# A change to a kernel

A Trainium2 kernel in raw Bass. Each change is traced through the code before it is run; then its result is given, and at the end why.

## The inputs

From the reference program:

~~~python
D_MODEL = 1024
BATCH = 1
SEQ = 256
DEPTH = 2
M_HEADS = 4
M_QK = 64
M_V = 128
M_WIDTH = M_HEADS * M_V
CONV_W = 4
A_HEADS = 8
A_HEAD_DIM = 64
A_WIDTH = A_HEADS * A_HEAD_DIM
Q_RANK = 256
KV_RANK = 128
IDX_HEADS = 8
IDX_DIM = 64
TOPK_MAX = 256
R_HEADS = 4
R_QK = 128
R_V = 128
R_WIDTH = R_HEADS * R_V
CHUNK = 128
Q_BLOCK = 128
N_BUCKETS = 32
MAX_DISTANCE = 128
ROPE_BASE = 10000.0
EPS = 1e-6
D_FF = -(((-8 * D_MODEL) // 3) // 256) * 256
IN_SPLITS = (M_HEADS * M_QK, M_HEADS * M_QK, M_WIDTH, M_HEADS, M_HEADS, M_WIDTH,
             Q_RANK, IDX_DIM, IDX_HEADS, KV_RANK,
             R_HEADS * R_QK, R_HEADS * R_QK, R_WIDTH, R_WIDTH,
             D_MODEL, D_MODEL, D_MODEL)
D_IN = sum(IN_SPLITS)
DEPTH_2 = 1
F32 = jnp.float32
PLE_DIM = 256
A_WIDTH_2 = A_HEADS * A_HEAD_DIM
MOBA_BLOCK = 256
MOBA_TOPK = 3
MOBA_QCHUNK = 16
SSD_D_INNER = D_MODEL
SSD_HEAD_DIM = 64
SSD_HEADS = SSD_D_INNER // SSD_HEAD_DIM
SSD_GROUPS = 2
SSD_D_STATE = 128
SSD_CONV = 4
def setup_inputs(seed=0):
    out = dict(first_inputs(seed))
    for name, value in second_inputs(seed + 1).items():
        if name != "x":
            out[name + "_2"] = value
    return out
def setup_inputs(seed=0):
    import zlib
    import numpy as np
    out = dict(_drawn_inputs(seed))
    spreads = {}
    factors = {'m_ibias': 64.0,
     'm_norm_g': 2.814,
     'a_kvnorm_g': 2.682,
     'd_skip_2': 9.285,
     'ssd_norm_g_2': 3.303,
     'b_rg_2': 14.205,
     'b_re_2': 19.499,
     'final_norm_g_2': 8.099,
     'conv_b_2': 2.892,
     'ffn_norm_g_2': 3.348}
    for name, (base, spread) in spreads.items():
        noise = np.random.default_rng([zlib.crc32(name.encode()), seed]).standard_normal(out[name].shape)
        drawn = base * np.exp(spread * noise) if base else spread * noise
        out[name] = jnp.asarray(drawn.astype(out[name].dtype))
    for name, factor in factors.items():
        out[name] = (out[name] * factor).astype(out[name].dtype)
    return out
~~~

## The kernel

This version passes the check below. Parts that the changes do not touch are left out, as marked.

~~~python
import math
from contextlib import ExitStack, contextmanager
import numpy as np
import concourse.bass as bass
from concourse import mybir
F32 = mybir.dt.float32
F32R = mybir.dt.float32r
ALU = mybir.AluOpType
ACT = mybir.ActivationFunctionType
AX = mybir.AxisListType
P = 128
SEQ = 256
TT = SEQ // P
D = 1024
# ... lines 15 to 18 left out
QC = 512
# ... lines 20 to 24 left out
TOPK = 64
# ... lines 26 to 37 left out
C_ID, C_MASK, C_QMASK, C_RET = 0, 128, 384, 512
# ... lines 39 to 41 left out
(S_N1, S_N2, S_NS, S_CW, S_CB, S_DTB, S_AL, S_DS, S_BR, S_SW, S_G1, S_END) = (
# ... lines 43 to 45 left out
        self.sem, self.reg, self.n = sem, 0, 0
# ... lines 47 to 51 left out
class Chain(Count):
    def __init__(self, sem, eng):
        super().__init__(sem)
        self.eng = eng
    def __call__(self, ins):
        ins.then_inc(self.sem, 1)
        self.eng.wait_ge(self.sem, self.up())
@contextmanager
def repeat(eng, name, trips, counts, per):
    with eng.Fori(0, trips) as i:
        saved = [(c, c.reg, c.n) for c in counts]
        for k, c in enumerate(counts):
# ... lines 64 to 69 left out
def program(nc, stream, const, small_in, x_in, onehot, relb, scratch, alibi, gains, p_in, out, per):
    ctx = ExitStack()
    with ctx:
        def sb(name, shape, dt=F32):
            return ctx.enter_context(nc.sbuf_tensor(name, shape, dt))
        def sem(name):
            return ctx.enter_context(nc.semaphore(name))
        raw = sb("raw", [P, RING, QK * QC])
        w_hi = sb("w_hi", [P, RING, QK * QC], F32R)
        w_lo = sb("w_lo", [P, RING, QK * QC], F32R)
        cst = sb("cst", [P, C_END])
        ident = cst[:, C_ID:C_ID + P]
# ... lines 82 to 86 left out
        small = sb("small", [P, L_END])
        x = sb("x", [P, TT, D])
        hT = sb("hT", [P, 2, KT, SEQ], F32R)
        xn = sb("xn", [P, TT, D])
        bias = sb("bias", [P, HEADS_A, WIN])
        mixT = sb("mixT", [P, 3, 2, 4, SEQ], F32R)
        heT = mixT[:, 0].rearrange("p a k t -> p (a k t)")[:, 0:2 * QK * SEQ].rearrange("p (a k t) -> p a k t", a=2, k=QK)
        logits = sb("logits", [P, HEADS_A, WIN])
        gates = sb("gates", [P, 2, TT, D])
# ... lines 96 to 101 stand in the diff
        rows2 = sb("rows2", [16, 2, SEQ])
        def ar(at, *shape):
            n = int(np.prod(shape))
            v = arena[:, at:at + n]
            if len(shape) == 2:
                return v.rearrange("p (a b) -> p a b", b=shape[1])
            if len(shape) == 3:
                return v.rearrange("p (a b c) -> p a b c", b=shape[1], c=shape[2])
            if len(shape) == 4:
                return v.rearrange("p (a b c d) -> p a b c d", b=shape[1], c=shape[2], d=shape[3])
            return v
# ... lines 113 to 117 left out
        gbuf, he = ar(0, TT, GLU), ar(TT * GLU, TT, GLU)
        K1 = 1024
        mqk_tok = ar(0, TT, 512)
        qkT = ar(0, 4, SEQ)
        conv_in = ar(K1, 4, SEQ + 3)
        m_out = ar(K1, TT, 4, 129)
        mv = ar(2 * K1 + 16, TT, 4, 129)
        sm = ar(3 * K1 + 64, TT, 512)
        A0 = 4 * K1 + 64
        rq = ar(A0, TT, 512)
        r_out = ar(A0, TT, 512)
        rk = ar(A0 + K1, TT, 512)
        rv = ar(A0 + 2 * K1, TT, 512)
        rg = ar(A0 + 3 * K1, TT, 512)
# ... lines 132 to 138 stand in the diff
        tmpy = mo
        qlatA = ar(0, 4, SEQ)
        qlatB = ar(A0 + K1, 4, SEQ)
        def qlat(h):
            return (qlatA if h < 4 else qlatB)[:, h % 4, :]
        bank = [ctx.enter_context(nc.psum_tensor(f"bank{i}", [P, 512], F32)) for i in range(8)]
        LIN, TR, AB = bank[0:2], bank[2:4], bank[4:8]
# ... lines 146 to 156 left out
        s_ad = sem("mix_read")
        s_var = sem("var_ready")
        s_std = sem("std_ready")
        s_rs = sem("rms_ready")
# ... lines 161 to 167 stand in the diff
        s_bf, s_bd = sem("bias_full"), sem("bias_read")
        s_exp = sem("exp_done")
        s_act = sem("act_out")
        s_x = sem("x_ready")
        s_g = sem("glu_gate")
        s_sm = sem("small_in")
        s_alibi = sem("alibi_in")
        s_cst = sem("const_in")
# ... lines 176 to 182 stand in the diff
        @block.sync
        def _(sp):
            sp.dma_start(x[:], x_in.rearrange("(t p) d -> p t d", p=P)).then_inc(s_cst, 16)
            sp.dma_start(cst[:], const).then_inc(s_cst, 16)
            sp.dma_start(relb_sb, relb).then_inc(s_cst, 16)
            sp.dma_start(onehot_sb, onehot).then_inc(s_cst, 16)
            sp.dma_start(small[:], small_in[0]).then_inc(s_sm, 16)
# ... lines 190 to 214 left out
        tok = [ar(0, TT, 512), ar(K1, TT, 512)]
        yb = ar(0, TT, D)
        conv2 = ar(2 * K1, 4, SEQ + 3)
        xbcT = [ar(3 * K1 + 16 + i * K1, 4, SEQ) for i in range(3)]
        xs = ar(6 * K1 + 16, TT, D)
        xdt = ar(8 * K1 + 16, TT, D)
        qkT2 = ar(10 * K1 + 16, 2, 4, SEQ)
        v2 = ar(12 * K1 + 16, TT, 512)
        cb = ar(13 * K1 + 16, 2, WIN)
# ... lines 224 to 229 left out
        tmpg2 = [ar(0, TT, 512), ar(K1, TT, 512)]
# ... lines 231 to 254 left out
        def _(pe):
            lo, tr, ab = Count(s_lo), Count(s_td), Count(s_ad)
            la, ld, nx, rot = Count(s_la), Count(s_ld), Count(s_nx), Count(s_rot)
            counts = [lo, tr, ab, la, ld, nx, rot]
# ... lines 259 to 264 left out
            def claim(b, reader):
# ... lines 266 to 268 left out
                c = la if reader == "act" else ld
                c.up()
                free[b] = (c, c.n)
            def product(lhs, nk, reader, between=None, feed=None, fed=False, each=None):
                if feed and not fed:
                    transposed(feed[0], KT // 2)
                for k0 in range(0, nk, QK):
# ... lines 276 to 281 left out
                    hi, lw = quarter()
# ... lines 283 to 313 left out
            def scores(b, at, k, q):
                pe.matmul(b[:, at:at + SEQ], k[:, 0:P], q, start=True, stop=True, skip_group_check=True)
                return pe.matmul(b[:, at + SEQ:at + WIN], k[:, P:SEQ], q[:, P:SEQ], start=True, stop=True,
                                 skip_group_check=True)
            def weighted(b, at, n, w, v):
                pe.matmul(b[:, at:at + n], w[:, 0:P], v(0), start=True, stop=True, skip_group_check=True)
                pe.matmul(b[:, at + n:at + 2 * n], w[:, P:SEQ], v(0), start=True, stop=False, skip_group_check=True)
                return pe.matmul(b[:, at + n:at + 2 * n], w[:, SEQ:WIN], v(1), start=False, stop=True,
                                 skip_group_check=True)
# ... lines 323 to 326 left out
            def layer(l):
# ... lines 328 to 330 left out
                def qk_by_feature():
                    pe.wait_ge(s_la, la.back(2))
                    transposed(lambda t, k: mqk_tok[:, t, k * P:(k + 1) * P], 4)
                product(hT, KT, "act", between=qk_by_feature)
                def small_by_feature():
                    pe.wait_ge(s_nx, nx.up())
# ... lines 337 to 339 left out
                for i in range(2):
                    hi, lw = quarter()
                    for f in range(4):
                        if f % 2 == 0:
                            claim(f // 2, "act")
                        for k in range(QK):
                            for n, (w, a) in enumerate(((hi, 0), (lw, 0), (hi, 1))):
                                mm = pe.matmul(LIN[f // 2][:, (f % 2) * SEQ:(f % 2 + 1) * SEQ], w[:, k, f * P:(f + 1) * P],
                                               cqT[:, a, k, :], start=(k == 0 and n == 0), stop=(k == QK - 1 and n == 2),
                                               skip_group_check=True)
# ... lines 350 to 352 left out
                def gate_rows():
                    pe.wait_ge(s_nx, nx.up())
# ... lines 355 to 361 left out
                for g in range(8):
# ... lines 363 to 365 left out
                    pe.matmul(b[:, P:WIN], qT[r, 1, g // 2, P:SEQ], kidxT[r, :], start=True, stop=True,
                              skip_group_check=True).then_inc(s_ab, 1)
                def gate_columns():
                    pe.wait_ge(s_nx, nx.up())
# ... lines 370 to 375 left out
                def rotated(src):
                    def turn():
                        pe.wait_ge(s_rot, rot.up())
# ... lines 379 to 399 left out
                pe.wait_ge(s_ad, ab.back(0))
                uk = small[:, L_UK:L_UK + 512].rearrange("p (a c) -> p a c", a=4)
                for j in range(4):
                    b = ab_bank()
                    r = slice(64 * (j % 2), 64 * (j % 2) + 64)
                    for i in range(2):
                        pair = 2 * (j // 2) + i
                        mm = pe.matmul(b[:, i * SEQ:(i + 1) * SEQ], uk[r, pair, :], qT[r, 0, pair, :], start=True, stop=True,
                                       skip_group_check=True)
                    mm.then_inc(s_ab, 1)
                def r_scores(h):
                    scores(ab_bank(), 0, rqT[:, 1, h, :], rqT[:, 0, h, :]).then_inc(s_ab, 1)
                    return ab.back(0)
# ... lines 413 to 420 left out
                pe.wait_ge(s_ad, ab.back(0))
                for h in range(HEADS_A):
                    b = ab_bank()
                    pe.matmul(b[:, 0:P], qlat(h)[:, 0:P], ckvT[:, 0:P], start=True, stop=True, skip_group_check=True)
                    pe.matmul(b[:, P:WIN], qlat(h)[:, P:SEQ], ckvT, start=True, stop=True,
                              skip_group_check=True).then_inc(s_ab, 1)
                def m_by_feature():
                    pe.wait_ge(s_nx, nx.up())
                    transposed(lambda t, k: m_out[:, t, k, 0:P], 4)
                def r_by_feature():
                    pe.wait_ge(s_nx, nx.up())
# ... lines 432 to 445 left out
                pe.wait_ge(s_ad, ab.back(0))
# ... lines 447 to 453 left out
                with repeat(pe, "ff_pe", FF_GROUPS - 1, counts, per):
# ... lines 455 to 459 left out
            def next_nx():
                pe.wait_ge(s_nx, nx.up())
# ... lines 462 to 464 left out
            def attention(latent):
                held = []
                def turned(h):
                    b = tr_bank()
                    for i in range(3):
                        mm = pe.transpose(b[:, i * P:(i + 1) * P], logits[:, h, i * P:(i + 1) * P], ident)
                    mm.then_inc(s_tr, 1)
                def value(h):
# ... lines 473 to 483 left out
                    pe.matmul(o, v[0], p[:, 0:SEQ], start=True, stop=False, skip_group_check=True)
                    mm = pe.matmul(o[:, P:SEQ], v[1], p[:, SEQ:WIN], start=False, stop=True, skip_group_check=True)
# ... lines 486 to 495 left out
                def out():
# ... lines 497 to 499 left out
                    uv = small[:, L_UV:L_UV + 512]
                    pe.wait_ge(s_ad, ab.back(0))
                    for j in range(2):
                        b = ab_bank()
                        for h in range(4 * j, 4 * j + 4):
                            mm = pe.matmul(b[64 * (h % 2):64 * (h % 2) + 64, (h // 2 % 2) * SEQ:(h // 2 % 2 + 1) * SEQ],
                                           uv[:, 64 * h:64 * h + 64], qlat(h), start=True, stop=True,
                                           skip_group_check=True)
                        mm.then_inc(s_ab, 1)
# ... lines 509 to 518 stand in the diff
                for k in range(QK):
                    for t in range(TT):
                        mm = pe.transpose(b[:, k * SEQ + t * P:k * SEQ + (t + 1) * P], he[:, t, k * P:(k + 1) * P], ident)
                mm.then_inc(s_tr, 1)
            def group():
                product(hT, KT, "dve")
            def down():
                pe.wait_ge(s_td, tr.back(0))
                for n in range(2):
                    hi, lw = quarter()
                    for t in range(TT):
                        for k in range(QK):
                            for a, w in ((0, hi), (1, hi), (0, lw)):
                                mm = pe.matmul(AB[2 * t + n][:, :], heT[:, a, k, t * P:(t + 1) * P], w[:, k, :],
                                               start=False, stop=True, skip_group_check=True)
                    mm.then_inc(s_used, 1)
            def small_product(c0, n):
                b = ab_bank()
                w = sw[:].rearrange("p a (k n) -> p a k n", k=KT)
                for t in range(TT):
                    for k in range(KT):
                        for i, (a, wa) in enumerate(((0, 0), (1, 0), (0, 1))):
                            mm = pe.matmul(b[:, t * n:(t + 1) * n], hT[:, a, k, t * P:(t + 1) * P], w[:, wa, k, c0:c0 + n],
                                           start=(k == 0 and i == 0), stop=(k == KT - 1 and i == 2), skip_group_check=True)
                mm.then_inc(s_ab, 1)
            def second():
                pe.wait_ge(s_x, xr.up())
                product(hT, KT, "act", feed=(x_cols, lambda: pe.wait_ge(s_x, xr.up())))
                pe.wait_ge(s_nx, nx.up())
                small_product(0, 16)
                def token_tiles(i):
                    def turn():
                        pe.wait_ge(s_la, la.back(2))
# ... lines 552 to 558 left out
                def decay_rows():
                    pe.wait_ge(s_nx, nx.up())
                    b = tr_bank()
                    for t in range(TT):
                        mm = pe.transpose(b[0:16, t * P:(t + 1) * P], da[:, t, :], ident)
                    mm.then_inc(s_tr, 1)
                def decay_columns():
                    pe.wait_ge(s_nx, nx.up())
                    b = tr_bank()
                    for t in range(TT):
                        mm = pe.matmul(b[:, t * 16:(t + 1) * 16], rows2[:, 1, t * P:(t + 1) * P], ident[0:16, 0:16], start=True,
                                       stop=True, skip_group_check=True)
# ... lines 571 to 574 left out
                for t in range(TT):
                    for i in range(2):
                        b = tr_bank()
                        for k in range(4):
                            mm = pe.transpose(b[:, k * P:(k + 1) * P], xbcT[i][:, k, t * P:(t + 1) * P], ident)
# ... lines 580 to 583 left out
                for h in range(HEADS_A):
# ... lines 585 to 587 left out
                    pe.matmul(b[:, 0:P], q[:, 0:P], k[:, 0:P], start=True, stop=True, skip_group_check=True)
                    pe.matmul(b[:, P:WIN], q[:, P:SEQ], k, start=True, stop=True, skip_group_check=True).then_inc(s_ab, 1)
                for g in range(4):
                    for h in range(4 * g, 4 * g + 4):
                        pe.matmul(ab_bank()[:, 0:SEQ], ident[0:16, h:h + 1].to_broadcast([16, P]), rows2[:, 1, :], start=True,
# ... lines 593 to 595 left out
                    if g == 0:
                        pe.wait_ge(s_nx, nx.up())
                    for h in range(4 * g, 4 * g + 4):
                        pe.wait_ge(s_pp, pp.up())
# ... lines 600 to 605 left out
                pe.wait_ge(s_ad, ab.back(0))
                product(mixT[:, 2], 4, "dve")
                product(mixT[:, 2], 4, "dve")
                pe.wait_ge(s_nx, nx.up())
# ... lines 610 to 626 left out
                with repeat(pe, "moe_pe", EXPERTS - 1, counts, per):
# ... lines 628 to 640 left out
            acts, pp, xr = Count(s_act), Count(s_pp), Count(s_x)
            counts += [acts, xr]
# ... lines 643 to 646 left out
            with repeat(pe, "layers_pe", LAYERS, counts, per) as l:
# ... lines 648 to 650 left out
            second()
        @block.scalar
        def _(act):
            hi = Count(s_hi)
            used, lin, tr, ab, raws = Count(s_used), Count(s_lin), Count(s_tr), Count(s_ab), [Count(s) for s in s_raw]
            var, arg, ad, rs, la, smc, pos = (Count(s_var), Count(s_arg), Count(s_ad), Count(s_rs), Count(s_la),
                                             Count(s_sm), Count(s_used))
            own = Chain(s_ch_a, act)
            smc.n = -16
            counts = [hi, used, lin, tr, ab, *raws, var, arg, ad, rs, la, smc, pos, own]
            def high():
                if hi.n >= TOTAL_Q:
                    return
                s = hi.n % RING
                act.wait_ge(s_raw[s], raws[s].up(16))
                if hi.n >= RING:
                    act.wait_ge(s_used, used.up())
                hi.n += 1
                act.activation(w_hi[:, s, :], raw[:, s, :], ACT.Copy).then_inc(s_hi, 1)
            def unit(n, read=None, first=None, mid=None, feed=None, fed=False, early=None):
# ... lines 671 to 687 left out
                if read is None:
                    for _ in range(n - made):
                        high()
                    pos.up(n)
                    lin.up()
# ... lines 693 to 697 left out
                act.wait_ge(s_lin, lin.up())
                read(0).then_inc(s_la, 1)
                act.wait_ge(s_used, pos.up(n))
                read(1).then_inc(s_la, 1)
                high()
            def roots(n, at=0):
                act.wait_ge(s_var, var.up())
                act.activation(tiny[:, 16:16 + n], tiny[:, at:at + n], ACT.Sqrt).then_inc(s_std, 1)
            def split(dst, nk, gain=None, start=0):
                for k0 in range(start, start + nk, 2):
# ... lines 708 to 711 left out
                    else:
                        for k in range(2):
                            i = act.activation(dst[:, 0, k0 + k, :], b[:, k * SEQ:(k + 1) * SEQ], ACT.Copy,
                                               scale=small[:, gain + k0 + k:gain + k0 + k + 1])
                        i.then_inc(s_th, 1)
            def exp(dst, src, scale=1.0, func=ACT.Exp):
                act.wait_ge(s_arg, arg.up())
                act.activation(dst, src, func, scale=scale).then_inc(s_exp, 1)
            def x_root():
                roots(2)
                act.wait_ge(s_rs, rs.up())
# ... lines 723 to 726 left out
            def layer(l):
                act.wait_ge(s_sm, smc.up(32))
# ... lines 729 to 733 left out
                act.wait_ge(s_arg, arg.up())
# ... lines 735 to 751 left out
                ad.up(8)
# ... lines 753 to 755 left out
                def decays():
                    for h in range(4):
                        act.wait_ge(s_ad, ad.up(1))
                        act.activation(wexp[:, h % SLOTS], wexp[:, h % SLOTS], ACT.Exp).then_inc(s_exp, 1)
                gate(0, 0, first=decays)
                ad.up(8)
                gate(0, 1, mid=lambda: roots(8))
                ad.up(4 + 8)
                gate(1, 0, mid=lambda: roots(8))
                ad.up(8)
# ... lines 766 to 779 left out
            def attend_latent():
# ... lines 781 to 783 left out
                for j in range(2):
                    act.wait_ge(s_ab, ab.up())
                    dst = mixT[:, 2, 0, 2 * j:2 * j + 2, :].rearrange("p k t -> p (k t)")
                    act.activation(dst, AB[ad.n % 4][:, :], ACT.Copy).then_inc(s_th, 1)
                    ad.up()
            def glu(first=None, feed=None):
# ... lines 790 to 797 left out
                act.wait_ge(s_lin, lin.up())
                act.activation(gbuf[:, 0, :], LIN[0][:, 0:GLU], ACT.Silu, scale=inv(0)).then_inc(s_g, 1)
                act.wait_ge(s_used, pos.up(4))
# ... lines 801 to 805 left out
            def feed_forward(name, groups, l):
                glu(first=x_root, feed=L_N2)
                act.dma_start(small[:], small_in[l + 1]).then_inc(s_sm, 16)
                act.dma_start(gain1, gains[0]).then_inc(s_sm, 16)
                with repeat(act, name, groups - 1, counts, per):
# ... lines 811 to 814 left out
                    pos.up(2)
# ... lines 816 to 818 left out
                pos.up(2)
            def second():
                act.wait_ge(s_sm, smc.up(32))
                act.dma_start(bflat, alibi).then_inc(s_alibi, 16)
                act.activation(sw[:, 0, :], small[:, S_SW:S_G1], ACT.Copy).then_inc(s_sw, 1)
                act.wait_ge(s_arg, arg.up())
                def by_token(i):
                    return lambda t: copy(tok[i][:, t, :], t)
                def silu_conv(i):
                    act.wait_ge(s_arg, arg.up())
                    v = xbcT[i].rearrange("p a t -> p (a t)")
                    act.activation(v, v, ACT.Silu).then_inc(s_act, 1)
                def dt_logs():
                    exp(tn(464, 32), tn(432, 32), -1.0)
                    exp(tn(528, 32), tn(496, 32), 1.0, ACT.Ln)
                    act.activation(tiny[:, 720:736], small[:, S_AL:S_AL + 16], ACT.Exp).then_inc(s_exp, 1)
# ... lines 835 to 843 left out
                ad.up(1 + 2 + HEADS_A)
# ... lines 845 to 849 left out
                for g in range(4):
                    for h in range(4 * g, 4 * g + 4):
                        act.wait_ge(s_ad, ad.up())
                        act.activation(wexp[:, h % SLOTS], wexp[:, h % SLOTS], ACT.Exp).then_inc(s_ex2, 1)
                    ad.up()
# ... lines 855 to 857 left out
                for j in range(2):
                    act.wait_ge(s_pv, LAYERS * HEADS_A + SSD_HEADS + 4 * (j + 1))
                    dst = mixT[:, 2, 0, 2 * j:2 * j + 2, :].rearrange("p k t -> p (k t)")
                    act.activation(dst, AB[ad.n % 4][:, :], ACT.Copy).then_inc(s_th, 1)
                    ad.up()
# ... lines 863 to 873 left out
                ad.up()
# ... lines 875 to 877 left out
                with repeat(act, "moe_act", EXPERTS - 1, counts, per):
                    for _ in range(2):
# ... lines 880 to 883 left out
                        pos.up(2)
# ... lines 885 to 888 left out
                pos.up(2)
# ... lines 890 to 892 left out
                pos.up(2)
# ... lines 894 to 897 left out
            for _ in range(RING):
                high()
            with repeat(act, "layers_act", LAYERS, counts, per) as l:
                layer(l)
            second()
# ... lines 903 to 908 stand in the diff
                    pool.wait_ge(s_hi, r * RING + (i + 1))
                    nc.gpsimd.tensor_tensor(w_lo[:, i, :], raw[:, i, :], w_hi[:, i, :].bitcast(F32),
                                            ALU.subtract).then_inc(s_lo, 1)
        @block.vector
        def _(dve):
            lin, pos, tr, th, ab, ad, std, exps, la, ld, g, pv, xr = (
                Count(s_lin), Count(s_used), Count(s_tr), Count(s_th), Count(s_ab), Count(s_ad), Count(s_std),
                Count(s_exp), Count(s_la), Count(s_ld), Count(s_g), Count(s_pv), Count(s_x))
            smc, rs = Count(s_sm), Count(s_rs)
            own = Chain(s_ch_d, dve)
            smc.n = -16
            counts = [lin, pos, tr, th, ab, ad, std, exps, la, ld, g, pv, smc, rs, own]
            def unit(n, read=None):
                v = lin.up()
                if read is None:
                    pos.up(n)
# ... lines 925 to 927 left out
                dve.wait_ge(s_used, pos.up(n))
                read(1)
            def col(at, i=0):
                return small[:, at + i:at + i + 1]
# ... lines 932 to 951 left out
            def x_stats(gain):
# ... lines 953 to 956 left out
                dve.wait_ge(s_rs, rs.up())
            def split(dst, nk, gain=None, start=0):
                for k0 in range(start, start + nk, 2):
# ... lines 960 to 962 left out
                    for k in range(2):
                        hi = dst[:, 0, k0 + k, :].bitcast(F32)
                        bk = b[:, k * SEQ:(k + 1) * SEQ]
                        if gain is None:
                            i = dve.tensor_tensor(dst[:, 1, k0 + k, :], bk, hi, ALU.subtract)
                        else:
                            i = dve.scalar_tensor_tensor(dst[:, 1, k0 + k, :], bk, col(gain, k0 + k), hi, ALU.mult, ALU.subtract)
# ... lines 970 to 973 left out
            def ab_bank():
                ad.up()
                dve.wait_ge(s_ab, ab.up())
                return AB[(ad.n - 1) % 4]
# ... lines 978 to 991 left out
            def small_norms():
                dve.wait_ge(s_la, la.up(2))
# ... lines 994 to 1000 left out
                for t in range(TT):
                    i = dve.tensor_scalar(sm[:, t, 256:320], sm[:, t, 256:320], tc(52, t), None, ALU.subtract)
# ... lines 1003 to 1007 left out
                for t in range(TT):
                    dve.tensor_scalar(sm[:, t, 0:256], sm[:, t, 0:256], tc(32, t), None, ALU.mult)
                    dve.scalar_tensor_tensor(sm[:, t, 384:512], sm[:, t, 384:512], tc(34, t), small[:, L_KV:L_KV + P],
# ... lines 1011 to 1013 left out
                i.then_inc(s_nx, 1)
# ... lines 1015 to 1019 left out
            def gate_logs():
# ... lines 1021 to 1026 left out
                dve.tensor_tensor(gif[:, :, 4:8], fx, tn(144, TT, 4), ALU.subtract).then_inc(s_nx, 1)
# ... lines 1028 to 1038 left out
            def gate_rows():
# ... lines 1040 to 1047 left out
                dve.tensor_tensor(rows[:, 3, :], rows[:, 1, :], rows[:, 4, :], ALU.add).then_inc(s_nx, 1)
            def index_scores():
                for h in range(8):
# ... lines 1051 to 1054 left out
                    dve.wait_ge(s_ad, ad.back(0))
# ... lines 1056 to 1059 left out
            def take(n):
                for _ in range(n):
                    for i, c in ((0, slice(0, P)), (1, slice(P, WIN))):
                        if i == 0:
                            dve.memset(tc(1001), 0.0)
                        j = dve.max(lflat[:, 2 * WIN + 8 * i:2 * WIN + 8 * i + 8], work[:, c])
                    own(j)
                    for i, c in ((0, slice(0, P)), (1, slice(P, WIN))):
                        if i == 0:
                            dve.memset(tc(1002), 0.0)
                        j = dve.match_replace(work[:, c], lflat[:, 2 * WIN + 8 * i:2 * WIN + 8 * i + 8], work[:, c], TAKEN)
                    own(j)
            def rotate(*which):
                cos4 = cosv.unsqueeze(2).broadcast_to([P, TT, 4, 64])
                sin4 = sinv.unsqueeze(2).broadcast_to([P, TT, 4, 64])
                for src, at, copied in which:
                    dve.wait_ge(s_la, la.up(copied))
# ... lines 1077 to 1119 left out
            def head_norm(o, gate):
                sq = xflat[:, 0:1024].rearrange("p (t h d) -> p t h d", t=TT, h=4)
                mean, var, r = tn(56, TT, 4), tn(0, TT, 4), tn(32, TT, 4)
                own(dve.tensor_reduce(mean, o, AX.X, ALU.add))
                own(dve.tensor_scalar(mean, mean, 1.0 / P, None, ALU.mult))
                own(dve.tensor_tensor(o, o, spread(mean), ALU.subtract))
                own(dve.tensor_tensor(sq, o, o, ALU.mult))
                own(dve.tensor_reduce(var, sq, AX.X, ALU.add))
                own(dve.tensor_scalar(var, var, 1.0 / P, None, ALU.mult))
                rstd(8)
                own(dve.tensor_tensor(o, o, spread(r), ALU.mult))
                dve.tensor_tensor(o, o, heads(gate), ALU.mult).then_inc(s_nx, 1)
# ... lines 1132 to 1137 left out
            def less_maximum():
                for t, v, n in score_parts:
                    i = dve.tensor_tensor(v, v, row[:, t, :].unsqueeze(2).broadcast_to([P, HEADS_A, n]), ALU.subtract)
                i.then_inc(s_arg, 1)
            def over_sum():
# ... lines 1143 to 1145 left out
                i.then_inc(s_nx, 1)
# ... lines 1147 to 1152 left out
            def attend_latent():
                def latent(j):
                    dve.wait_ge(s_pv, pv.back(HEADS_A - 2 - 2 * j if j == 3 else 1))
                    ad.up()
                    dve.tensor_copy(two_heads(j), AB[(ad.n - 1) % 4][:, :]).then_inc(s_ad, 1)
# ... lines 1158 to 1166 left out
                for j in range(2):
                    dve.wait_ge(s_th, th.up())
                    ab.up()
                    ad.up()
                    dst = mixT[:, 2, 1, 2 * j:2 * j + 2, :].rearrange("p k t -> p (k t)")
                    hi = mixT[:, 2, 0, 2 * j:2 * j + 2, :].rearrange("p k t -> p (k t)").bitcast(F32)
                    dve.tensor_tensor(dst, AB[(ad.n - 1) % 4][:, :], hi, ALU.subtract).then_inc(s_ad, 1)
            def two_heads(j):
                return (qlatA if j < 2 else qlatB)[:, 2 * (j % 2):2 * (j % 2) + 2, :].rearrange("p a t -> p (a t)")
            def branch(g, n, first=False, last=False):
                def read(t):
# ... lines 1178 to 1185 left out
                    if last and t == 1:
                        i.then_inc(s_nx, 1)
                return read
            def residual(n):
                def read(t):
# ... lines 1191 to 1193 left out
                    if t == 1:
                        dve.memset(tc(1003), 0.0).then_inc(s_nx, 1)
                return read
            def glu(scale=None):
                lin.up()
                for t in range(TT):
                    dve.wait_ge(s_g, g.up())
                    if t == 1:
                        pos.up(4)
# ... lines 1203 to 1206 left out
            def hidden_low():
                dve.wait_ge(s_th, th.up())
                tr.up()
                b = TR[(tr.n - 1) % 2]
                dve.tensor_tensor(heT[:, 1].rearrange("p k t -> p (k t)"), b[:, :],
                                  heT[:, 0].rearrange("p k t -> p (k t)").bitcast(F32), ALU.subtract).then_inc(s_td, 1)
# ... lines 1213 to 1219 stand in the diff
                glu()
                with repeat(dve, name, groups - 1, counts, per):
                    hidden_low()
                    glu()
                    pos.up(2)
                hidden_low()
                dve.wait_ge(s_used, pos.up(2))
                x_back()
            def layer(l):
                dve.wait_ge(s_sm, smc.up(32))
                x_stats(L_N1)
                small_norms()
                dve.wait_ge(s_la, la.up(2))
# ... lines 1233 to 1245 left out
                index_scores()
                rotate((rk, 1024, 6))
                b = tr_bank()
                dve.tensor_copy(tiny[:, 184:192], b[:, 8:16]).then_inc(s_arg, 1)
# ... lines 1250 to 1256 stand in the diff
                        b = tr_bank()
                        dve.tensor_copy(dst[:, 2 * j:2 * j + 2, :].rearrange("p a t -> p (a t)"), b[:, :]).then_inc(s_td, 1)
                decay_args()
                dve.wait_ge(s_b, 64)
                dve.wait_ge(s_ad, ad.back(0))
                own(dve.tensor_tensor(logits[:], bias[:], keep.unsqueeze(1).broadcast_to([P, HEADS_A, WIN]), ALU.add))
                mlstm()
                dve.wait_ge(s_ad, ad.back(0))
# ... lines 1265 to 1269 left out
                dve.wait_ge(s_la, la.up(4))
# ... lines 1271 to 1276 left out
                dve.wait_ge(s_ad, ad.back(0))
                dve.wait_ge(s_la, la.up(2))
# ... lines 1279 to 1283 left out
                dve.wait_ge(s_ad, ad.back(0))
# ... lines 1285 to 1288 left out
                dve.wait_ge(s_la, la.up(8))
# ... lines 1290 to 1299 left out
                dve.wait_ge(s_la, la.up(4))
# ... lines 1301 to 1315 left out
            def route():
# ... lines 1317 to 1320 left out
                for t in range(TT):
                    i = dve.scalar_tensor_tensor(lg[:, t, :], b[:, 20 * t:20 * t + 20], tc(X_INV, t),
                                                 small[:, S_BR:S_BR + 20], ALU.mult, ALU.add)
                i.then_inc(s_ad, 1)
                dve.wait_ge(s_ad, ad.back(0))
# ... lines 1326 to 1329 left out
                dve.tensor_tensor(gp, lg[:, :, 0:4], m1.broadcast_to(four), ALU.subtract).then_inc(s_arg, 1)
# ... lines 1331 to 1343 left out
                dve.tensor_tensor(tn(952, TT, 4), m2.broadcast_to(four), m1.broadcast_to(four), ALU.subtract).then_inc(s_arg, 1)
# ... lines 1345 to 1356 left out
                own(dve.tensor_tensor(comb.rearrange("p t (g j) -> p t g j", g=4), og.unsqueeze(3).broadcast_to([P, TT, 4, 4]),
                                      cig.unsqueeze(2).broadcast_to([P, TT, 4, 4]), ALU.mult))
            def second():
                dve.wait_ge(s_sm, smc.up(32))
                g = small[:, S_N1:S_N1 + KT]
# ... lines 1362 to 1367 stand in the diff
                    i = dve.tensor_tensor(xn[:, t, :], x[:, t, :], gain1, ALU.mult)
                own(i)
                split(hT, QK, S_N1, KT // 2 + QK)
                rstd(2)
# ... lines 1372 to 1376 left out
                own(dve.tensor_tensor(tiny[:, 0:2], tiny[:, 0:2], first_inv, ALU.mult))
                own(dve.tensor_tensor(tiny[:, 0:2], tiny[:, 0:2], first_inv, ALU.mult))
                rstd(2)
                dve.tensor_tensor(tiny[:, X_INV:X_INV + 2], tiny[:, 32:34], first_inv, ALU.mult).then_inc(s_rs, 1)
# ... lines 1381 to 1388 stand in the diff
                for t in range(TT):
                    i = dve.scalar_tensor_tensor(f[:, t, :], b[:, 16 * t:16 * t + 16], tc(X_INV, t),
                                                 small[:, S_DTB:S_DTB + 16], ALU.mult, ALU.add)
                i.then_inc(s_ad, 1)
                dve.wait_ge(s_ad, ad.back(0))
# ... lines 1394 to 1398 left out
                dve.tensor_tensor(da, dt, tiny[:, 720:736].unsqueeze(1).broadcast_to([P, TT, 16]), ALU.mult).then_inc(s_nx, 1)
# ... lines 1400 to 1421 left out
                dve.tensor_tensor_scan(rows2[:, 1, :], ones[:], rows2[:, 0, :], 0.0, ALU.mult, ALU.add).then_inc(s_nx, 1)
# ... lines 1423 to 1437 left out
                dve.wait_ge(s_ad, ad.back(0))
                def by_head(v):
                    return v.rearrange("p t (h d) -> p t h d", h=SSD_HEADS)
                def gate_z(i):
                    dve.wait_ge(s_ad, ad.back(0))
# ... lines 1443 to 1449 left out
                dve.wait_ge(s_la, la.up(2 * 8))
                for g in range(4):
                    for h in range(4 * g, 4 * g + 4):
                        b = ab_bank()
                        if h >= SLOTS:
                            dve.wait_ge(s_pp, h - SLOTS + 1)
                        dve.scalar_tensor_tensor(wexp[:, h % SLOTS, 0:SEQ], b[:, 0:SEQ], cs[:, 0, h:h + 1], mask,
                                                 ALU.subtract, ALU.add)
                        dve.scalar_tensor_tensor(wexp[:, h % SLOTS, SEQ:WIN], b[:, P:SEQ], cs[:, 1, h:h + 1], mask[:, 0:P],
                                                 ALU.subtract, ALU.add).then_inc(s_ad, 1)
                    if g == 0:
                        skip = small[:, S_DS:S_DS + 16].unsqueeze(1).broadcast_to([P, TT, 16])
                        dve.tensor_tensor(by_head(yb), by_head(xs), over(skip), ALU.mult)
                        dve.tensor_tensor(by_head(xdt), by_head(xs), over(dt), ALU.mult).then_inc(s_nx, 1)
                    for h in range(4 * g, 4 * g + 4):
                        dve.wait_ge(s_ex2, h + 1)
                        dve.tensor_tensor(prob[:, h % SLOTS], wexp[:, h % SLOTS], cb[:, h // 8, :], ALU.mult).then_inc(s_pp, 1)
# ... lines 1467 to 1477 left out
                    ad.up()
                    yv = by_head(yb)[:, :, 4 * g:4 * g + 4, :]
                    src = AB[(ad.n - 1) % 4][:, :].rearrange("p (h t d) -> p t h d", h=4, t=TT)
# ... lines 1481 to 1485 left out
                for j in range(2):
                    dve.wait_ge(s_th, th.up())
                    ad.up()
                    dst = mixT[:, 2, 1, 2 * j:2 * j + 2, :].rearrange("p k t -> p (k t)")
                    hi = mixT[:, 2, 0, 2 * j:2 * j + 2, :].rearrange("p k t -> p (k t)").bitcast(F32)
                    dve.tensor_tensor(dst, AB[(ad.n - 1) % 4][:, :], hi, ALU.subtract).then_inc(s_ad, 1)
# ... lines 1492 to 1497 left out
                i.then_inc(s_nx, 1)
                dve.wait_ge(s_la, la.up(2 * 4))
# ... lines 1500 to 1514 left out
                with repeat(dve, "moe_dve", EXPERTS - 1, counts, per) as e:
                    for i in range(2):
                        hidden_low()
                        glu(lambda t: comb[:, t, bass.ds(e + i, 1)])
                        pos.up(2)
                hidden_low()
                glu(lambda t: comb[:, t, EXPERTS - 1:EXPERTS])
                pos.up(2)
                hidden_low()
                dve.wait_ge(s_used, pos.up(2))
                x_back()
                split(hT, KT)
                dve.wait_ge(s_la, la.up(4))
                for n in range(2):
                    for t in range(TT):
                        cols = slice(n * 512, (n + 1) * 512)
                        dve.wait_ge(s_la, la.up())
                        own(dve.tensor_tensor(ple[:, t, cols], ple[:, t, cols], tmpg2[n][:, t, :], ALU.mult))
                        own(dve.tensor_tensor(x[:, t, cols], x[:, t, cols], ple[:, t, cols], ALU.add))
                        own(squares(x[:, t, cols], xn[:, t, cols], D, 2 * n + t))
                own(dve.tensor_tensor(tiny[:, 0:2], tiny[:, 0:2], tiny[:, 2:4], ALU.add))
                dve.wait_ge(s_sm, smc.up(32))
                rstd(2)
                for t in range(TT):
                    dve.scalar_tensor_tensor(xn[:, t, :], x[:, t, :], tc(32, t), gain2, ALU.mult, ALU.mult).then_inc(s_x, 1)
            dve.wait_ge(s_cst, 64)
            dve.wait_ge(s_z, 1)
            for i in range(TT):
                dve.wait_ge(s_bf, i + 1)
                dve.tensor_copy(windows[:, i * WIN:(i + 1) * WIN], bank[i][0:HEADS_A, 0:WIN]).then_inc(s_bd, 1)
            for _ in range(2):
                dve.memset(tiny[:, 1000:1001], 0.0).then_inc(s_x, 1)
                dve.wait_ge(s_x, xr.up())
            with repeat(dve, "layers_dve", LAYERS, counts + [xr], per) as l:
                layer(l)
            second()
def split_rows(w):
    k, n = w.shape
    q = w.reshape(k // (QK * P), QK, P, n // QC, QC).transpose(3, 0, 2, 1, 4)
    return q.reshape(-1, P, QK * QC)
# ... lines 1555 to 1564 left out
def layer_stream(a, l):
# ... lines 1566 to 1568 left out
    small = np.concatenate([cq, kidx, widx, mi, mf, np.zeros((D, 48), np.float32), ckv], 1)
    p = {n: a[n][l] for n in ("p_m", "p_a", "p_r")}
    pr = split_rows(p["p_r"])
    parts = [split_rows(small), split_rows(np.concatenate([mq, mk], 1)), split_rows(mv), split_rows(rq),
# ... lines 1573 to 1585 left out
def second_params(a):
# ... lines 1587 to 1589 left out
    sw = np.concatenate([dtw, a["w_rg_2"][0], a["w_re_2"][0]], 1).reshape(KT, P, 36).transpose(1, 0, 2).reshape(P, 8 * 36)
    return np.concatenate([columns(a["mix_norm_g_2"][0]), columns(a["ffn_norm_g_2"][0]), columns(a["ssd_norm_g_2"][0]), cw,
                           columns(a["conv_b_2"][0]), rep(a["dt_bias_2"][0]), rep(a["a_log_2"][0]), rep(a["d_skip_2"][0]),
                           rep(a["b_rg_2"][0]), rep(a["b_re_2"][0]), sw, columns(a["final_norm_g"])], 1)
def alibi_bias():
    i = np.arange(P)
    out = np.zeros((P, HEADS_A, WIN), np.float32)
# ... lines 1597 to 1610 left out
def constants():
    f = np.float32
    i = np.arange(P)
    pos = np.arange(SEQ)
    mask = np.where(pos[None, :] >= i[:, None], 0, -BIG).astype(f)
    qmask = np.where(i[None, :] <= i[:, None], 0, -BIG).astype(f)
    lg = np.log1p(-np.exp2(-5.0 - np.arange(4)))
    diff = pos[None, :] - i[:, None]
    ret = [np.where(diff >= 0, np.exp(np.maximum(diff, 0) * g) * P ** -0.5, 0).astype(f) for g in lg]
    ang = pos.astype(f)[:, None] * (f(10000.0) ** (-np.linspace(0, 1, 64).astype(f)))[None, :]
# ... lines 1621 to 1623 left out
    onehot = np.zeros((BUCKETS, TT, WIN), f)
# ... lines 1625 to 1631 left out
def kernel(**a):
# ... lines 1633 to 1642 left out
    arrays = {
        "stream": np.concatenate(quarters),
        "const": const,
        "small_in": np.stack([layer_params(a, l) for l in range(LAYERS)]
                             + [np.concatenate([second, np.zeros((P, L_END - S_END), np.float32)], 1)]),
# ... lines 1648 to 1664 left out
~~~

## The check

Each version is built for the chip and then run in the instruction-level simulator with its race detector on. The run must end, and the outputs must be finite and agree with the reference within bounds. A version can fail by a data race, a semaphore race, a deadlock, NaN or inf, wrong values, a read of memory that it has not written, or a refusal by the build. The simulator fills memory that was never written with NaN and refuses most reads of bytes that still belong to an earlier tile. The race detector takes semaphore waits and drains, with what follows from them, as order. Queue order serves between TensorE's matmuls and transposes, except in the row-tile case below; on another engine it does not order a compute instruction's write after an earlier compute instruction's read, whatever the distance. It also counts as data races, when nothing orders them, two engines on one PSUM bank and 32-partition quadrant, reads included; two matmuls from different row tiles of one tiling mode into one bank and quadrant; and two Pool instructions in which different Q7 cores both read or both write the same 16 partitions, the cores being counted from each operand's start partition. A wait on an engine's compute instruction covers its earlier compute instructions. Most reads of SBUF or PSUM bytes last written under another tensor's name are refused, padding included.

## Change 1, to the kernel above

~~~diff
--- before.py
+++ after.py
@@ -96,6 +96,7 @@
         arena = sb("arena", [P, 14 * 1024 + 64])
         tiny = sb("tiny", [P, 1024])
         ones = sb("ones", [16, SEQ])
+        zeros = sb("zeros", [16, P], F32R)
         wexp = sb("wexp", [P, SLOTS, WIN])
         prob = sb("prob", [P, SLOTS, WIN])
         sw = sb("sw", [P, 2, 8 * 36], F32R)
@@ -132,7 +133,6 @@
         mo = ar(A0 + 4 * K1, TT, 512)
         qT = ar(A0 + 5 * K1, 2, 4, SEQ)
         rqT = ar(A0 + 7 * K1, 2, 4, SEQ)
-        rot = ar(A0 + 9 * K1, TT, 4, 64)
         kidxT = ar(A0 + 9 * K1 + 512, SEQ)
         ckvT = ar(A0 + 9 * K1 + 768, SEQ)
         conv_out = qkT
@@ -161,7 +161,7 @@
         s_nx = sem("normed")
         s_arg = sem("exp_arg")
         s_ex2 = sem("decay_exp")
-        s_pp = sem("pool_probs")
+        s_pp = sem("head_weights")
         s_sw = sem("small_weights_hi")
         s_rot = sem("rotated")
         s_pv = sem("values_summed")
@@ -176,7 +176,6 @@
         s_b = sem("bias_moved")
         s_ch_d = sem("dve_chain")
         s_ch_a = sem("act_chain")
-        s_ch_p = sem("pool_chain")
         s_out = sem("out_written")
         s_z = sem("cleared")
         block = ctx.enter_context(nc.Block())
@@ -509,10 +508,9 @@
                 return step, out
             def seed():
                 pe.wait_ge(s_ad, ab.back(0))
-                for t in range(TT):
-                    for n in range(2):
-                        pe.matmul(AB[2 * t + n][:, :], ident, x[:, t, n * 512:(n + 1) * 512], start=True, stop=False,
-                                  skip_group_check=True)
+                for b in AB:
+                    pe.matmul(b[:, :], zeros[:], zeros[:, 0:1].to_broadcast([16, QC]), start=True, stop=False,
+                              skip_group_check=True)
             def hidden():
                 pe.wait_ge(s_ld, ld.back(0))
                 b = tr_bank()
@@ -903,6 +901,7 @@
         @block.gpsimd
         def _(pool):
             nc.gpsimd.memset(ones[:], 1.0)
+            nc.gpsimd.tensor_scalar(zeros[:], ones[:, 0:P], 0.0, None, ALU.mult)
             nc.gpsimd.memset(mv[:, :, :, P:P + 1], 1.0).then_inc(s_z, 1)
             with pool.Fori(0, TOTAL_Q // RING) as r:
                 for i in range(RING):
@@ -1213,7 +1212,8 @@
             def x_back():
                 for n in range(2):
                     for t in range(TT):
-                        i = dve.tensor_copy(x[:, t, n * 512:(n + 1) * 512], AB[2 * t + n][:, :])
+                        v = x[:, t, n * 512:(n + 1) * 512]
+                        i = dve.tensor_tensor(v, AB[2 * t + n][:, :], v, ALU.add)
                     i.then_inc(s_x, 1)
                 dve.wait_ge(s_x, xr.up(2))
             def feed_forward(name, groups):
@@ -1250,7 +1250,7 @@
                 dve.tensor_copy(tiny[:, 176:184], b[:, 0:8]).then_inc(s_td, 1)
                 dve.wait_ge(s_td, tr.back(0))
                 exps.up()
-                take(8)
+                take(TOPK // 8)
                 taken()
                 for dst in (rqT[:, 0], rqT[:, 1]):
                     for j in range(2):
@@ -1362,6 +1362,8 @@
                 dve.tensor_tensor(g, g, small[:, S_G1:S_G1 + KT], ALU.mult).then_inc(s_arg, 1)
                 dve.memset(conv2[:, :, 0:3], 0.0)
                 split(hT, KT // 2, S_N1)
+                dve.wait_ge(s_sw, 1)
+                dve.tensor_tensor(sw[:, 1, :], small[:, S_SW:S_G1], sw[:, 0, :].bitcast(F32), ALU.subtract).then_inc(s_nx, 1)
                 x_squares()
                 split(hT, QK, S_N1, KT // 2)
                 for t in range(TT):
@@ -1381,8 +1383,6 @@
                 dve.wait_ge(s_rs, rs.up())
                 for t in range(TT):
                     dve.tensor_scalar(x[:, t, :], xn[:, t, :], first_inv[:, t:t + 1], None, ALU.mult)
-                dve.wait_ge(s_sw, 1)
-                dve.tensor_tensor(sw[:, 1, :], small[:, S_SW:S_G1], sw[:, 0, :].bitcast(F32), ALU.subtract).then_inc(s_nx, 1)
                 unit(4)
                 b = ab_bank()
                 f = tn(400, TT, 16)
~~~

### Trace

1. Hunks in order.
- H1 adds `zeros`, [16, 128] F32R, 512 bytes a partition.
- H2 drops the view `rot`. `kidxT` and `ckvT` keep their offsets.
- H3 changes the text name of `s_pp`.
- H4 drops semaphore `s_ch_p`.
- H5: `seed()` writes each bank of `AB` with a zeros product instead of `ident` times `x`.
- H6: Pool writes `zeros` from `ones`.
- H7: `x_back` adds `AB` to `x` instead of copying.
- H8: `take(8)` becomes `take(TOPK // 8)`.
- H9 and H10 move the `s_sw` wait and the `sw[:, 1, :]` subtract with its `s_nx` increment earlier in the vector `second()`.

2. H1, space: 512 bytes are added. The total cannot be formed, since `RING` and other sizes are left out, and the growth is small.

3. H2 to H4. `rot` is only a view, and the PE block has its own local `rot = Count(s_rot)`. Whether the left-out part of the vector `rotate` names the view cannot be read. `s_ch_p`: the Pool block is fully in view (two memsets, the loop with `pool.wait_ge(s_hi, ...)` and the subtract), and nothing there waits on or increments it. No wait goes with it. The `s_pp` variable is unchanged, so its waits stand.

4. H8: `TOPK = 64`, so 64 // 8 = 8 trips, an integer. Identical.

5. H5, shapes and legality. The stationary operand is `zeros[:]`, K=16 by M=128. The moving operand is `zeros[:, 0:1]` broadcast to [16, 512]. The output is [128, 512] fp32, which is 2048 bytes, one bank. Both operands are F32R and start at partition 0. A zero-step operand already stands in `ident[0:16, h:h + 1].to_broadcast([16, P])`. `zeros` is written by an instruction with an F32R output, like `w_lo`, which Pool also writes.

6. H5, accumulation. Each of the four banks gets one `start=True` matmul over 128 partitions and 512 columns. The Trainium skill's page on PSUM says such a matmul clears the written bits over its bank and quadrants, then overwrites and sets them. So all 512 columns hold 0 with the bit set, and `down()` with `start=False` accumulates onto 0. The sum of expert or feed-forward products ends in the bank without `x`.

7. H5, row tiles. Is a K=16 matmul followed by a K=128 matmul in one bank unordered? `down()` opens with `pe.wait_ge(s_td, tr.back(0))`. DVE raises that after reading the transposes of `hidden()`, whose `mm.then_inc(s_tr, 1)` belongs to a PE instruction. If `seed()` is issued before those transposes, as a seed must be, that increment covers it. The call sites are left out, but the diff does not alter them. The suspicion is answered by the `s_td` wait.

8. H7, values. Formerly the bank held x + sum and was copied. Now the bank holds the sum, and `v = AB + v` gives x + sum, provided `x` is unchanged between seed and `x_back`. In the printed feed-forward loop, DVE does `hidden_low`, `glu` and `pos.up(2)`, with no write of `x`. The moe loop is the same, with `comb` factors. For n=0,t=0 bank `AB[0]` goes to columns 0:512. For n=1,t=1 bank `AB[3]` goes to columns 512:1024. This matches `AB[2 * t + n]` in `down`.

9. H7, legality and order. One PSUM input and one SBUF input on VectorE is allowed; only a second PSUM tensor would read as zeros. In place over identical bytes, there is no shifted overlap. The wait `dve.wait_ge(s_used, pos.up(2))` still precedes both calls, and s_x is still raised twice. `x` was last written well before, by `residual`, with many self-waits between.

10. H9, deadlock. DVE waits `s_sw` ≥ 1 after its first split. ACT raises it in `second()` right after `smc.up(32)`, before `act.wait_ge(s_arg, ...)`, so it needs nothing that comes later on DVE. No cycle appears.

11. H9, count order. The increment of `s_nx` serves the PE wait before `small_product(0, 16)`. The next printed one is at `da`, after the PE product has been read, so the order of increments stays. `small_product` reads `sw` half 0 (ACT, carried by the s_sw wait), `sw` half 1 (this instruction), and all of `hT`, which the preceding `product(hT, KT, ...)` reads too and so must have awaited.

12. H10, what the old increment also covered. The writes `x <- xn * first_inv` used to stand before that increment. Is some reader now loose? The next DVE self-wait is `i.then_inc(s_ad, 1)` followed by `dve.wait_ge(s_ad, ad.back(0))`, after those writes. PE between them reads `hT`, `sw` and ACT's `tok`, and ACT's `by_token` writes `tok` in the arena. No printed access to `x` or `xn` falls in the gap.

13. H6, who orders `zeros` for PE? Pool writes `zeros`, then the `mv` memset raises `s_z`. DVE waits `s_z` ≥ 1 and later releases PE, and PE's products depend on `s_lo` from later Pool instructions. The write to read across engines is ordered.

14. H6, on Pool itself. The sequence is `nc.gpsimd.memset(ones[:], 1.0)` followed at once by `nc.gpsimd.tensor_scalar(zeros[:], ones[:, 0:P], 0.0, None, ALU.mult)`. The second reads columns 0 to 127 of the 16 partitions the first has just written. The memset carries no increment, no wait and no drain stands between them, and no instruction separates them. Does queue order close it? Both operands start at partition 0 and span 16, so core 0 does both shares; the Trainium skill's GPSIMD page warns of a different core's writes and says a core starts the next instruction after finishing its share. On silicon the pair looks safe. The check, however, takes waits and drains, with what follows from them, as order, and between compute instructions grants queue order only to TensorE's matmuls and transposes, except in the row-tile case. The special clause on Q7 cores adds races and grants no order.

15. Does the file treat such a pair as needing a wait? `class Chain` exists for it. `own(...)` follows each dependent step in `head_norm`, and even the two memsets of `tiny[:, 1000:1001]` are each followed by a wait on `s_x`. The first Pool read of `ones` has no counterpart. If the stale value were NaN, NaN times 0.0 would be NaN, so the read is not harmless by arithmetic.

16. Weighing. The seed, the residual add and the moved subtract each close on a printed line. What remains is the read of `ones` straight after its write on Pool, with nothing in between that the detector counts as order; it sits at the start of the kernel on every schedule. The remaining doubt is whether same-core Pool order is accepted for a read after a write. The forecast is a data race on `ones`.

Verdict before the run: it fails with a data race (chance of passing: 36 in 100).

### Result

The version failed with a data race.

~~~text
RaceCondition: Single-core race (core 0)
READ(ones) without proper synchronization with prior op WRITE(ones) which is Pool instruction #5, but this READ is only synchronized with Pool instructions through #4.
Prior Instruction I-5657 :  PL Memset out=[dt.float32@ones_set:[[256, 16], [1, 256]]] mode=Const constant=1065353216 
Current Instruction I-5658 :  PL TensorScalarPtr out=[dt.float32r@zeros_set:[[128, 16], [1, 128]]] in=[dt.float32@ones_set:[[256, 16], [1, 128]], 0] op0=AluOpType.mult reverse0=False op1=AluOpType.bypass reverse1=False apply_transpose=False is_tensor_scalar_addr=False is_scalar_tensor_tensor=False is_tensor_tensor_scan=False negate_second_output=False 
~~~

## Trying a fix

Steps 14 and 15 found it: Pool instruction #5 writes `ones`, and I-5658, the new `zeros` product, reads it while synchronized only through #4. The repair needs a completion wait between them; a semaphore of its own leaves the counts of `s_z` unchanged.

~~~diff
--- before.py
+++ after.py
@@ -177,4 +177,5 @@
         s_ch_d = sem("dve_chain")
         s_ch_a = sem("act_chain")
+        s_ones = sem("ones_ready")
         s_out = sem("out_written")
         s_z = sem("cleared")
@@ -901,5 +902,6 @@
         @block.gpsimd
         def _(pool):
-            nc.gpsimd.memset(ones[:], 1.0)
+            nc.gpsimd.memset(ones[:], 1.0).then_inc(s_ones, 1)
+            pool.wait_ge(s_ones, 1)
             nc.gpsimd.tensor_scalar(zeros[:], ones[:, 0:P], 0.0, None, ALU.mult)
             nc.gpsimd.memset(mv[:, :, :, P:P + 1], 1.0).then_inc(s_z, 1)
~~~

The memset raises `s_ones` on completion and Pool waits for it before reading `ones`, so the reported read is ordered. One semaphore takes the place of the dropped `s_ch_p`, and `s_z` keeps its single increment. The wait needs no other engine, so it adds no deadlock. The remaining risk is a second fault hidden by this early stop, in the F32R broadcast seed, the in-place add or the moved `sw` subtract; none is evident. Chance of passing: 80 in 100.

The patched version passed the check.

The pass confirms that the missing order between the two Pool instructions was the fault; the patched version was not run on a chip. The patch cures it with one wait on completion and keeps the whole change. No other printed Pool instruction reads `ones`. The broadcast seed, the add in `x_back` and the moved `sw` subtract passed together; no run tested one alone.

## Why change 1 failed

The deciding rule is the check's: waits and drains, with what follows from them, count as order, and between compute instructions queue order serves only TensorE's matmuls and transposes, except in the row-tile case. Before the change, no printed Pool instruction read `ones`; its printed reader, DVE's `tensor_tensor_scan`, stands behind DVE's wait on `s_z`.

For the chip: both operands start at partition 0 and cover 16 partitions, so one Q7 core owns both shares. The Trainium skill's GPSIMD page says a core starts instruction N+1 as soon as it finishes its share of N, and warns of a different core's writes. Harm on silicon is therefore unclear.

The trace in hindsight. The forecast was right. Step 14 decided it, by applying the check's rule on order to the adjacent pair; step 15 sets it against the file's `Chain` habit. Step 13's "The write to read across engines is ordered" holds for `zeros`, through the later Pool increment of `s_z`, and does not touch the Pool pair. The patched version keeps that increment and DVE's wait for 1 as they were.

The result settles step 16's doubt: same-core Pool order is not accepted for a read after a write. It does not settle step 14's "On silicon the pair looks safe". Steps 3 and 7 rest partly on left-out lines, namely the body of `rotate` and the call sites of `seed()`; the patched version keeps those edits and passes. Step 7's "as a seed must be" goes too far: a seed must precede `down()`, and nothing printed puts it before the transposes of `hidden()`.

To carry over. When a change adds a Pool instruction that reads what an earlier Pool instruction wrote, look for order between the two: a drain, or a wait before the reader that covers an increment of the writer or of a Pool compute instruction after it. The check does not take Pool queue order, even within one core's partitions.
